# A change to a kernel

A Trainium2 kernel in Tile for eight cores. Each change is traced through the code before it is run; then its result is given, and at the end why.

## The inputs

From the reference program:

~~~python
D_MODEL = 1024
BATCH = 1
SEQ = 512
DEPTH = 2
GRID_W = 64
CTX_LEN = 256
EPS = 1e-6
CONV_DIM = 512
CONV_K = 31
MLSTM_HEADS = 4
MLSTM_DIM = 1024
MLSTM_HEAD_DIM = MLSTM_DIM // MLSTM_HEADS
MLSTM_CHUNK = 64
M_INIT = -1e30
ATTN_HEADS = 8
ATTN_KV_HEADS = 2
ATTN_GROUP = ATTN_HEADS // ATTN_KV_HEADS
ATTN_HEAD_DIM = 64
ATTN_DIM = ATTN_HEADS * ATTN_HEAD_DIM
KV_DIM = ATTN_KV_HEADS * ATTN_HEAD_DIM
Q_BLOCK = 128
ROPE_THETA = 10000.0
D_FF = 2816
FFN_CONV_K = 3
N_BRANCH = 3
IN_SIZES = (2 * CONV_DIM, 3 * MLSTM_DIM, MLSTM_DIM, 4 * MLSTM_HEADS, ATTN_DIM, KV_DIM, KV_DIM, N_BRANCH * D_MODEL)
N_IN = sum(IN_SIZES)
kernel_name = "hybrid_conv_mlstm_gqa_prefix_dit_block"
_drawn_inputs = setup_float32
def setup_float32(seed: int = 0) -> dict:
    key = jax.random.key(0)
    ks = jax.random.split(key, 32)
    f32 = jnp.float32
    D = D_MODEL
    L = DEPTH
    def nrm(i, shape, scale):
        return jax.random.normal(ks[i], shape, f32) * scale
    fb = jnp.linspace(3.0, 6.0, MLSTM_HEADS, dtype=f32)
    zh = jnp.zeros((MLSTM_HEADS,), f32)
    gate_base = jnp.concatenate([zh, fb, zh, fb])
    return {
        "x": nrm(0, (BATCH, SEQ, D), 1.0),
        "c": nrm(1, (BATCH, D), 1.0),
        "ctx": nrm(2, (BATCH, CTX_LEN, D), 1.0),
        "c_ctx": nrm(3, (D,), 1.0),
        "ada_w": nrm(4, (L, D, 6 * D), 0.5 * D ** -0.5),
        "ada_b": nrm(5, (L, 6 * D), 0.02),
        "norm1_w": 1.0 + nrm(6, (L, D), 0.02),
        "norm2_w": 1.0 + nrm(7, (L, D), 0.02),
        "w_in": nrm(8, (L, D, N_IN), D ** -0.5),
        "branch_gate_b": nrm(9, (L, N_BRANCH * D), 0.02),
        "conv_dw_w": nrm(10, (L, CONV_K, CONV_DIM), CONV_K ** -0.5),
        "conv_dw_b": nrm(11, (L, CONV_DIM), 0.02),
        "conv_ln_w": 1.0 + nrm(12, (L, CONV_DIM), 0.02),
        "conv_ln_b": nrm(13, (L, CONV_DIM), 0.02),
        "w_conv_out": nrm(14, (L, CONV_DIM, D), CONV_DIM ** -0.5),
        "mlstm_gate_b": gate_base + nrm(15, (L, 4 * MLSTM_HEADS), 0.1),
        "mlstm_norm_w": 1.0 + nrm(16, (L, MLSTM_DIM), 0.02),
        "w_mlstm_out": nrm(17, (L, MLSTM_DIM, D), MLSTM_DIM ** -0.5),
        "q_norm_w": 1.0 + nrm(18, (L, ATTN_HEAD_DIM), 0.02),
        "k_norm_w": 1.0 + nrm(19, (L, ATTN_HEAD_DIM), 0.02),
        "w_attn_out": nrm(20, (L, ATTN_DIM, D), ATTN_DIM ** -0.5),
        "w_out": nrm(21, (L, D, D), D ** -0.5),
        "ffn_w_up": nrm(22, (L, D, 2 * D_FF), D ** -0.5),
        "ffn_conv_w": nrm(23, (L, FFN_CONV_K, 2 * D_FF), FFN_CONV_K ** -0.5),
        "ffn_conv_b": nrm(24, (L, 2 * D_FF), 0.02),
        "ffn_w_down": nrm(25, (L, D_FF, D), D_FF ** -0.5),
    }
def setup_float32(seed=0):
    import zlib
    import numpy as np
    out = dict(_drawn_inputs(seed))
    spreads = {}
    factors = {'norm1_w': 7.08,
     'norm2_w': 6.32,
     'branch_gate_b': 8.0,
     'conv_dw_b': 8.0,
     'conv_ln_w': 8.0,
     'conv_ln_b': 8.0,
     'mlstm_norm_w': 8.0,
     'q_norm_w': 8.0,
     'k_norm_w': 8.0,
     'ffn_conv_b': 6.809}
    for name, (base, spread) in spreads.items():
        noise = np.random.default_rng([zlib.crc32(name.encode()), seed]).standard_normal(out[name].shape)
        drawn = base * np.exp(spread * noise) if base else spread * noise
        out[name] = jnp.asarray(drawn.astype(out[name].dtype))
    for name, factor in factors.items():
        out[name] = (out[name] * factor).astype(out[name].dtype)
    return out
def setup_inputs():
    return {k: jnp.asarray(v).astype(jnp.bfloat16) for k, v in setup_float32(0).items()}
~~~

## The kernel

This version passes the check below. Parts that the changes do not touch are left out, as marked.

~~~python
import numpy as np
import ml_dtypes
import concourse.bass as bass
from concourse import mybir
BF = mybir.dt.bfloat16
H = mybir.dt.float16
F32 = mybir.dt.float32
ACTF = mybir.ActivationFunctionType
ALU = mybir.AluOpType
AXX = mybir.AxisListType.X
RG = [list(range(8))]
ALL8 = ("core_a", "core_b", "hbm")
EPS = 1e-6
P = 128
# ... lines 15 to 17 left out
R_BGB, R_LNW, R_LNB, R_CDB, R_DW, R_MN = 0, 3, 7, 11, 12, 43
NB = 44
F_W, F_B, NF = 0, 18, 24
C_Q, C_K, C_V, C_AV, C_G, C_AQ, C_AK, C_CA, C_CG, C_MO, C_BG = (
# ... lines 22 to 32 left out
def _constants():
    i = np.arange(P)
    ident = np.eye(P, dtype=np.float32)
# ... lines 36 to 63 left out
def kernel(tc, ins, outs):
    nc = tc.nc
    V, G, T = nc.vector, nc.gpsimd, nc.tensor
# ... lines 67 to 74 left out
    with es:
        es.enter_context(nc.allow_low_precision(reason="16-bit stages feeding 16-bit matmuls"))
        cp = es.enter_context(tc.sbuf_pool(name="const", bufs=1))
        wp = es.enter_context(tc.sbuf_pool(name="weights", bufs=1))
        ap_ = es.enter_context(tc.sbuf_pool(name="acts", bufs=1))
        rp = es.enter_context(tc.sbuf_pool(name="rot", bufs=2))
        psA = es.enter_context(tc.psum_pool(name="psA", bufs=3))
        psB = es.enter_context(tc.psum_pool(name="psB", bufs=2))
        psM = es.enter_context(tc.psum_pool(name="psM", bufs=3))
        def pa(name="pa"):
            return psA.tile([P, 512], F32, name=name, tag="A")
        def pb(name="pb"):
            return psB.tile([P, 512], F32, name=name, tag="B")
        def pm(name="pm"):
            return psM.tile([P, 512], F32, name=name, tag="M")
# ... lines 90 to 94 left out
        def v8(ap, n):
            return ap.rearrange("p (r t) -> p r t", t=n)
        nosync = mybir.DependencyInfo(mybir.DependencyClass.NoSync, mybir.DependencyReason.DATA)
        class Act:
            load, phase = None, []
            def _do(self, i):
                if self.load is not None:
                    tc.add_manual_dep(i.ins, self.load.ins.name, nosync, reason="table order")
                self.phase.append(i)
                return i
            def table(self, name):
                i = nc.scalar.preload_act_table_set(name)
                for j in self.phase:
                    tc.add_manual_dep(i.ins, j.ins.name, nosync, reason="table order")
                self.load, self.phase = i, []
            def activation(self, out, in_, func, **k):
                i = nc.scalar.activation(out, in_, func, **k)
                return self._do(i) if func in (ACTF.Exp, ACTF.Ln, ACTF.Tanh, ACTF.Silu) else i
            def copy(self, *a, **k):
                return nc.scalar.copy(*a, **k)
        S = Act()
        def set_log():
            S.table("natural_log_exp_and_others")
        def set_exp():
            S.table("exp_and_others")
        def set_silu():
            S.table("silu_and_others")
        def after(first, then):
            tc.add_manual_dep(then.ins, first.ins.name,
                              mybir.DependencyInfo(mybir.DependencyClass.Sync, mybir.DependencyReason.DATA),
                              reason="keep weight loads out of the exchange")
        class Queue:
            last = None
            def dma_start(self, **k):
                i = nc.sync.dma_start(**k)
                if self.last is not None:
                    tc.add_manual_dep(i.ins, self.last.ins.name, nosync, reason="load order")
# ... lines 132 to 134 left out
        wib = {}
# ... lines 136 to 175 left out
        def load_win(l):
            t = wp.tile([P, 8, C_MO], BF, name=f"wi{l}", tag="wi")
            wi[l] = t
            def ld(c0, n, off):
                return win_piece(l, t, c0, n, off)
            h = pid // 2
            kv = pid // 4
            first = ld(C_CA, 64, pid * 64)
            ld(C_CG, 64, pid * 64 + 512)
            g = wp.tile([P, 8, 16], BF, name=f"wg{l}", tag="wg")
            wg16[l] = g
            SP.dma_start(out=g[:], in_=ins["w_in"][l][:, 5120:5136].rearrange("(k p) n -> p k n", p=P))
            ld(C_V, 128, pid * 128 + 3072)
            ld(C_AV, 64, kv * 64 + 5776)
            second = ld(C_AQ, 64, pid * 64 + 5136)
            if l == 0:
                SP.dma_start(out=cf[:], in_=d_f32[:, :])
                SP.dma_start(out=cs16[:], in_=d_cs[:, :])
            ld(C_AK, 64, kv * 64 + 5648)
            ld(C_Q, 256, h * 256 + 1024)
            ld(C_K, 256, h * 256 + 2048)
            return first, second
        def load_wib(l):
            t = wp.tile([P, 8, 512], BF, name=f"wib{l}", tag="wib")
# ... lines 200 to 215 left out
        def load_ffn(l):
            wu[l] = wp.tile([P, 8, 704], BF, name=f"wu{l}", tag="wu")
            for h in range(2):
                d = SP.dma_start(out=wu[l][:, :, 352 * h:352 * h + 352],
                                 in_=ins["ffn_w_up"][l][:, bass.ds(pid * 352 + 2816 * h, 352)].rearrange("(k p) n -> p k n", p=P))
            wd[l] = wp.tile([P, 3, 1024], BF, name=f"wd{l}", tag="wd")
            SP.dma_start(out=wd[l][:, 0:2, :],
                         in_=ins["ffn_w_down"][l][bass.ds(pid * 352, 256), :].rearrange("(k p) n -> p k n", p=P))
            SP.dma_start(out=wd[l][0:96, 2, :], in_=ins["ffn_w_down"][l][bass.ds(pid * 352 + 256, 96), :])
            return d
# ... lines 226 to 228 left out
        xn = ap_.tile([96, 1024], BF, name="xn", tag="rs")
        sel = cp.tile([P, 4], F32, name="sel")
        gb16 = cp.tile([P, 2, 16], BF, name="gb16")
        for l in range(2):
            vb[l] = cp.tile([NB, P], BF, name=f"vb{l}")
            V.memset(vb[l][:], 0.0)
            vf[l] = cp.tile([NF, P], BF, name=f"vf{l}")
# ... lines 236 to 238 left out
        nc.scalar.dma_start(out=xn[0:32], in_=ins["ctx"][0])
        nc.scalar.dma_start(out=xn[32:96], in_=ins["x"][0])
# ... lines 241 to 244 left out
        gbf = ins["mlstm_gate_b"].rearrange("l n -> (l n)").unsqueeze(0).broadcast_to([P, 32])
        SP.dma_start(out=gb16[:].rearrange("p l n -> p (l n)"), in_=gbf)
        win0 = load_win(0)
        load_wib(0)
        load_vf(0)
        ident, eye2, rot, bones, ones = (cb[:, 0:128], cb[:, 128:192], cb[:, 192:320], cb[:, 320:448], cb[:, 448:576])
        identf, tri, msk = cf[:, 0:128], (cf[:, 128:256], cf[:, 256:384]), (cf[:, 384:512], cf[:, 512:640])
# ... lines 252 to 264 left out
        car = cp.tile([1, 64], F32, name="car")
        G.memset(car[:], -1e30)
        NU = 416
        ub = cp.tile([P, NU], H, name="ub")
        G.memset(ub[:], 0.0)
        avt = cp.tile([P, 6, 66], H, name="avt")
        G.memset(avt[:], 1.0)
        vv = cp.tile([P, 6, 130], H, name="vv")
        G.memset(vv[:], 1.0)
        identh = cp.tile([P, P], H, name="identh")
        V.tensor_copy(identh[:], ident)
        kta = cp.tile([P, 768], H, name="kta")
        G.memset(kta[:], 1.0)
        qta = cp.tile([P, 768], H, name="qta")
        xt = cp.tile([P, 8, 96], F32, name="xt")
        pst = psA.tile([P, 8, 96], BF, name="pst", tag="A")
        for k in range(8):
            T.transpose(pst[:, k, :], xn[0:96, k * P:(k + 1) * P], ident[0:96, 0:96])
        V.tensor_copy(xt[:], pst[:])
        vta, vt, vtf, wdg, mods, A1, A2, gbs = {}, {}, {}, {}, {}, {}, {}, {}
        def rsqrt_act(out, in_, scale):
            S.activation(out, in_, ACTF.Ln, bias=eps[0:in_.shape[0], :], scale=scale)
            S.activation(out, out, ACTF.Exp, scale=-0.5)
        def prep_va(l, anchor=None):
            n = NA
            ps = psA.tile([P, P], BF, name="psva", tag="A")
            i = T.transpose(ps[:, 0:n], va[l][0:n, :], ident[0:n, 0:n])
            if anchor is not None:
                tc.add_manual_dep(i.ins, anchor.ins.name, nosync, reason="not before")
# ... lines 294 to 304 stand in the diff
            t = cp.tile([P, NB], F32, name=f"vt{l}")
            vt[l] = t
            i = V.tensor_copy(t[:], ps[:, 0:NB])
            if behind is not None:
                tc.add_manual_dep(i.ins, behind.ins.name, nosync, reason="not before")
            V.tensor_scalar(t[:, R_BGB:R_BGB + 3], t[:, R_BGB:R_BGB + 3], 0.5, None, ALU.mult)
            V.tensor_scalar(t[:, R_MN:R_MN + 1], t[:, R_MN:R_MN + 1], 0.5, None, ALU.mult)
            w2 = cp.tile([P, 17, 2], BF, name=f"w2{l}")
            V.memset(w2[:], 0.0)
            for p, q, a, n, tap in ((0, 0, 1, 15, 1), (0, 1, 1, 16, 0), (1, 0, 0, 16, 0), (1, 1, 1, 15, 1)):
                V.tensor_scalar(w2[64 * p:64 * p + 64, a:a + n, q], t[0:64, R_DW + tap:R_DW + tap + 2 * n - 1:2], 0.5, None,
                                ALU.mult)
            wdg[l] = cp.tile([P, 34, 64], BF, name=f"wdg{l}", tag="wdg")
            V.tensor_tensor(wdg[l][:], bcast(eye2, 1, 34), bcast(w2[:].rearrange("p s q -> p (s q)"), 2, 64), ALU.mult)
        def prep_gates(l):
            tmp = rp.tile([P, 8, 4, 4], F32, name="gtmp", tag="w512", bufs=2)
            V.tensor_tensor(tmp[:].rearrange("p k a h -> p (k a) h"),
                            wg16[l][:].rearrange("p k (a h) -> p (k a) h", h=4),
                            bcast(sel[:], 1, 32), ALU.mult)
            V.tensor_reduce(wi[l][:, :, C_G:C_G + 4], tmp[:], AXX, ALU.add)
            tmp2 = rp.tile([P, 4, 4], F32, name="gtmp2")
            V.tensor_tensor(tmp2[:], gb16[:, l].rearrange("p (a h) -> p a h", h=4), bcast(sel[:], 1, 4), ALU.mult)
            gbs[l] = cp.tile([P, 4], F32, name=f"gbs{l}")
            V.tensor_reduce(gbs[l][:], tmp2[:], AXX, ALU.add)
        def exchange(out, in_, stream=None, **kw):
            with tc.collective(replica_groups=RG, shared_outs=[out], sems=1, stream=stream) as cc:
                (recv,) = cc.sems
                inc = cc.remote_dma_broadcast_einops(out, in_, remote_sem=recv, **kw)
                cc.wait_inc(recv, inc, acquire=[out])
        silu = cp.tile([P, 8, 4], H, name="silu")
        def prep_silu():
# ... lines 336 to 338 left out
            S.activation(ce[:], ce[:], ACTF.Exp, scale=-1.0)
            V.tensor_scalar(ce[:], ce[:], 1.0, None, ALU.add)
            V.reciprocal(ce[:], ce[:])
            V.tensor_tensor(ce[:], cT, ce[:], ALU.mult)
            V.tensor_copy(silu[:, :, 0:2], ce[:])
            V.tensor_tensor(silu[:, :, 2:4], ce[:], silu[:, :, 0:2], ALU.subtract)
        def ada(l):
            ps = pa("psada")
            for i in range(6):
                for k in range(8):
                    T.matmul(ps[:, 4 * i:4 * i + 4], wa[l][:, k, i * P:(i + 1) * P], silu[:, k, :],
                             start=(k == 0), stop=(k == 7))
            ms = cp.tile([P, 6, 2], F32, name=f"ms{l}")
            p3 = ps[:, 0:24].rearrange("p (i v) -> p i v", v=4)
            V.tensor_tensor(ms[:], p3[:, :, 2:4], bcast(vta[l][:, A_ADAB:A_ADAB + 6], 2, 2), ALU.add)
            done = V.tensor_tensor(ms[:], ms[:], p3[:, :, 0:2], ALU.add)
            gm = cp.tile([P, 8, 12], F32, name=f"gm{l}")
            exchange(gm[:], ms[:].rearrange("p i v -> p (i v)"), stream="m", repeat="R p f -> S p R f")
            return gm, done
        def prep_mods(l, gm):
            m = gm[:].rearrange("p r w -> p (r w)").rearrange("p (c k v) -> p c k v", c=6, k=8)
            mods[l] = m
            for D, c, r in ((A1, 1, A_N1), (A2, 4, A_N2)):
                D[l] = cp.tile([P, 8, 2], F32, name=f"A{c}{l}")
                V.scalar_tensor_tensor(D[l][:], m[:, c], 1.0, bcast(vta[l][:, r:r + 8], 2, 2), ALU.add, ALU.mult)
        def norm_gather(l, which, t0, late_mod=False):
            Tn = 96 - t0
            A, shc = ((A1, 0), (A2, 3))[which - 1]
            segs = [(0, 32 - t0, Tn)] + ([(1, 0, 32)] if t0 == 0 else [])
            g = ap_.tile([P, 8, 8, Tn], H, name=f"G{which}{l}", tag="g")
            sq = rp.tile([P, 8, 96], BF, name="sq", tag="b96", bufs=3)
            ps = pa("psn")
            for hf in range(2):
                hs = slice(4 * hf, 4 * hf + 4)
                S.activation(sq[:, hs, 0:Tn], xt[:, hs, t0:96], ACTF.Square)
                for k in range(4 * hf, 4 * hf + 4):
                    T.matmul(ps[:, 0:Tn], ones, sq[:, k, 0:Tn], start=(k == 0), stop=(k == 7))
            r = rp.tile([P, 96], F32, name="rn")
            rsqrt_act(r[:, 0:Tn], ps[:, 0:Tn], 1.0 / 1024)
            xa = ap_.tile([P, 8, 96], F32, name=f"xa{which}{l}", tag="rs")
            if late_mod:
                V.tensor_tensor(xa[:], xt[:], bcast(r[:], 1, 8), ALU.mult)
            src = xa[:, :, 0:Tn] if late_mod else xt[:, :, t0:96]
            for v, a, b in segs:
                V.tensor_tensor(xa[:, :, a:b], src[:, :, a:b], bcast(A[l][:, :, v], 2, b - a), ALU.mult)
            if not late_mod:
                V.tensor_tensor(xa[:, :, 0:Tn], xa[:, :, 0:Tn], bcast(r[:, 0:Tn], 1, 8), ALU.mult)
            hs_ = rp.tile([P, 8, Tn], H, name=f"hs{Tn}", tag="b96", bufs=3)
            for v, a, b in segs:
                done = V.tensor_tensor(hs_[:, :, a:b], xa[:, :, a:b], bcast(mods[l][:, shc, :, v], 2, b - a), ALU.add)
            exchange(g[:], hs_[:], repeat="R p k t -> S p R k t")
            return g, done
# ... lines 391 to 393 left out
        gm, done = ada(0)
        after(done, win0[0])
        prep_mods(0, gm)
        g_first, done = norm_gather(0, 1, 0, True)
# ... lines 398 to 407 left out
        def layer(l, g):
            want = l == 0
            t0 = 0 if want else 32
            Tn = 96 - t0
            xs, cs_ = slice(32 - t0, Tn), slice(0, 32 - t0)
            W = wi[l]
# ... lines 414 to 422 left out
            pmm = [None]
            def proj(c0, n, do_c=True, px_=pm, pc_=pm):
                Wt = W
                if c0 >= C_MO:
                    Wt, c0 = wib[l], c0 - C_MO
                px = px_("px")
                for k in range(8):
                    T.matmul(v8(px[0:n, :], 64), Wt[:, k, c0:c0 + n], g[:, :, k, 32:96], start=(k == 0), stop=(k == 7))
                pc = None
                if do_c:
                    pc = pc_("pc")
                    for k in range(8):
                        pmm[0] = T.matmul(v8(pc[0:n, 0:256], 32), Wt[:, k, c0:c0 + n], g[:, :, k, 0:32], start=(k == 0), stop=(k == 7))
                return px, pc
            rx = ap_.tile([P, 8, 6, Tn], H, name=f"rx{l}", tag="q23")
            prep_gates(l)
            set_exp()
            px, pc = proj(C_CA, 128, want)
# ... lines 441 to 469 left out
            for pr in range(3):
                ps = pm("psvg")
                for j in range(2):
                    b = pr * 2 + j
                    for k in range(8):
                        mm = T.matmul(ps[:, 196 * j:196 * j + 196], gl[k][:, b * P:(b + 1) * P], W[:, k, C_V:C_V + 196], start=(k == 0), stop=(k == 7))
# ... lines 476 to 479 left out
            anchors = [mm]
# ... lines 481 to 499 left out
            fc = ap_.tile([P, 2, 6], F32, name=f"fc{l}", tag="fc")
# ... lines 501 to 517 left out
            mr = ap_.tile([64, P], F32, name=f"mr{l}", tag="mr")
            V.tensor_scalar(mr[:], loc[:], cc_[:, 0:1], None, ALU.max)
            mbt = ap_.tile([P, 2, 768], F32, name=f"mb{l}", tag="mb")
            mb = [mbt[:, d, :] for d in range(2)]
# ... lines 522 to 534 left out
            V.tensor_tensor(b[:], p3[:], sinT, ALU.mult)
            V.tensor_tensor(qta[0:64, 256:768], a[0:64], b[0:64], ALU.add)
            V.tensor_tensor(kta[0:64, 256:768], a[64:128], b[64:128], ALU.add)
            V.tensor_copy(qta[0:64, 0:256], ay[1][0:64, 0:256])
            V.tensor_copy(kta[0:64, 0:256], ay[1][64:128, 0:256])
            core = ap_.tile([P, 6144], H, name=f"core{l}", tag="gl")
            snd = core[:, 0:16 * Tn].rearrange("p (r b t) -> p r b t", r=8, b=2)
# ... lines 542 to 544 left out
            ptx = ap_.tile([P, 2, 6, 512], H, name=f"PTx{l}", tag="q01")
            def conv_diag():
                for _, o, n, tt, tn in segs:
                    ps = pm("pcv")
                    m = n // 2
                    for j in range(17):
                        T.matmul(ps[:, 0:m], wdg[l][:, 2 * j:2 * j + 2, :].rearrange("p q c -> p (q c)"),
                                 ub[:, o + j - 8:o + j - 8 + m], start=(j == 0), stop=(j == 16))
                    for q in range(2):
                        S.activation(snd[0:64, :, 0, tt][:, :, q:tn:2], v8(ps[64 * q:64 * q + 64, 0:m], tn // 2), ACTF.Identity,
                                     bias=vt[l][64 * q:64 * q + 64, R_CDB:R_CDB + 1])
                exchange(rx[0:64, :, 0, :], snd[0:64, :, 0, :], stream="c", rearrange="R p S t -> S p R t")
            conv_diag()
            nm = ap_.tile([P, 6], F32, name=f"nm{l}", tag="nm")
            for qb in range(0 if want else 2, 6):
                p1 = pb("s1")
                T.matmul(p1[:, 0:256], qta[0:64, qb * P:(qb + 1) * P], kta[0:64, 0:256], start=True, stop=True)
                V.reduce_max(nm[:, qb:qb + 1], p1[:, 0:256], AXX)
                if qb >= 2:
                    p2 = pb("s2")
                    T.matmul(p2[:], qta[0:64, qb * P:(qb + 1) * P], kta[0:64, 256:768], start=True, stop=True)
                    t = rp.tile([P, 1], F32, name="nm2")
                    V.reduce_max(t[:], p2[:], AXX)
                    V.tensor_tensor(nm[:, qb:qb + 1], nm[:, qb:qb + 1], t[:], ALU.max)
            for lo, nb in ((256, 4), (0, 2)) if want else ((256, 4),):
                pr_ = pb("pnm")
                for j in range(nb):
                    T.transpose(pr_[0:1, j * P:(j + 1) * P], nm[:, lo // P + j:lo // P + j + 1], identf)
                V.tensor_scalar(qta[64:65, lo:lo + nb * P], pr_[0:1, 0:nb * P], -1.0, None, ALU.mult)
            def attention(lo, nb):
                n = nb * P
                kbs = 6 if lo else 2
                pe = []
                for kb in range(kbs):
                    p1 = pb("sT")
                    T.matmul(p1[:, 0:n], kta[0:65, kb * P:(kb + 1) * P], qta[0:65, lo:lo + n], start=True, stop=True)
                    e = (pe_x if lo else pe_c)[:, kb, :]
                    S.activation(e[:, 0:n], p1[:, 0:n], ACTF.Exp)
                    pe.append(e)
                po = pb("po")
                for i in range(nb):
                    for kb in range(kbs):
                        T.matmul(po[:, 65 * i:65 * i + 65], pe[kb][:, i * P:(i + 1) * P], avt[:, kb, 0:65],
                                 start=(kb == 0), stop=(kb == kbs - 1))
                p3 = po[:, 0:65 * nb].rearrange("p (i c) -> p i c", c=65)
                rd = rp.tile([P, 4], F32, name="rd")
                V.reciprocal(rd[:, 0:nb], p3[:, :, 64])
                ao = rp.tile([P, 4, 64], H, name="ao", tag="b512", bufs=6)
                V.tensor_tensor(ao[:, 0:nb, :], p3[:, :, 0:64], bcast(rd[:, 0:nb], 2, 64), ALU.mult)
                pt_ = psB.tile([P, 512], H, name="pat", tag="B")
                for i in range(nb):
                    T.transpose(pt_[0:64, i * P:(i + 1) * P], ao[:, i, :], identh[:])
                tt, tn = (xs, 64) if lo else (cs_, 32)
                S.copy(snd[64:128, :, 0, tt], v8(pt_[0:64, 0:n], tn))
            attention(256, 4)
# ... lines 600 to 632 stand in the diff
                n = nq * P
                q0 = lo // P
                for sb in range(q0 + nq):
                    i = sb - q0
                    for d in range(2):
                        bias = aa[:, d, sb:sb + 1]
                        o = PT[lo](d, sb)
                        if i < 0:
                            S.activation(o[:, 0:n], mb[d][:, lo:lo + n], ACTF.Exp, scale=-1.0, bias=bias)
                            continue
                        dg = rp.tile([P, P], F32, name="dg", tag="dg", bufs=4)
                        V.scalar_tensor_tensor(dg[:], mb[d][:, lo + i * P:lo + (i + 1) * P], bias, msk[d], ALU.subtract, ALU.max)
                        S.activation(o[:, i * P:(i + 1) * P], dg[:], ACTF.Exp, scale=-1.0)
# ... lines 646 to 698 stand in the diff
            V.tensor_scalar(mu[:, 0:Tn], ps[:, 0:Tn], 1.0 / 512, None, ALU.mult)
            xc = rp.tile([P, 4, 96], F32, name="xc", tag="t96", bufs=4)
            for j in range(2):
# ... lines 702 to 708 stand in the diff
            rsqrt_act(rl[:, 0:Tn], ps[:, 0:Tn], 1.0 / 512)
            V.tensor_tensor(xc[:, :, 0:Tn], xc[:, :, 0:Tn], bcast(rl[:, 0:Tn], 1, 4), ALU.mult)
            V.tensor_tensor(xc[:, :, 0:Tn], xc[:, :, 0:Tn], bcast(vt[l][:, R_LNW:R_LNW + 4], 2, Tn), ALU.mult)
            V.tensor_tensor(xc[:, :, 0:Tn], xc[:, :, 0:Tn], bcast(vt[l][:, R_LNB:R_LNB + 4], 2, Tn), ALU.add)
            zc = rp.tile([P, 4, 96], F32, name="zc", tag="t96", bufs=4)
            V.tensor_scalar(zc[:, :, 0:Tn], xc[:, :, 0:Tn], -40.0, None, ALU.max)
            S.activation(zc[:, :, 0:Tn], zc[:, :, 0:Tn], ACTF.Exp, scale=-1.0)
            S.activation(zc[:, :, 0:Tn], zc[:, :, 0:Tn], ACTF.Ln, bias=1.0)
# ... lines 717 to 742 stand in the diff
            def branch(pool, w, k0, nk, src, half):
                ps = pool("br")
                for j in range(4):
                    c0 = (half * 4 + j) * P
                    for r in range(nk):
                        T.matmul(ps[:, j * Tn:(j + 1) * Tn], w[:, k0 + r, c0:c0 + P], src[:, r, 0:Tn],
                                 start=(r == 0), stop=(r == nk - 1))
                return ps
            def gated(ps, half, i):
                t = rp.tile([P, 4, 96], F32, name=f"mt{i}", tag="t96", bufs=4)
                V.tensor_tensor(t[:, :, 0:Tn], ps[:, 0:4 * Tn].rearrange("p (j t) -> p j t", j=4),
                                rx[:, half * 4:half * 4 + 4, 3 + i, :], ALU.mult)
                return t
            bra = [branch(pb, wca[l], 0, 4, at, half) for half in range(2)]
            brc = [branch(pm, wca[l], 4, 4, yc, half) for half in range(2)]
            hm = rx[:, :, 1, :].bitcast(BF)
            sq = rp.tile([P, 8, 96], BF, name="sqm", tag="b96", bufs=3)
            V.tensor_tensor(sq[:, :, 0:Tn], hm, hm, ALU.mult)
            y = ap_.tile([P, 8, 96], F32, name=f"ym{l}", tag="rs")
            V.tensor_tensor(y[:, :, 0:Tn], hm, rx[:, :, 2, :], ALU.mult)
            ps = pa("psm")
            for r in range(8):
                T.matmul(ps[:, (r // 2) * Tn:(r // 2 + 1) * Tn], ones, sq[:, r, 0:Tn], start=(r % 2 == 0), stop=(r % 2 == 1))
            rm = rp.tile([P, 4, 96], F32, name="rm", tag="t96", bufs=4)
            rsqrt_act(rm[:, :, 0:Tn], ps[:, 0:4 * Tn].rearrange("p (h t) -> p h t", h=4), 1.0 / 256)
            ymb = rp.tile([P, 8, 96], H, name="ymb", tag="b96", bufs=3)
            y4 = y[:].rearrange("p (h j) t -> p h j t", j=2)
            m4 = ymb[:].rearrange("p (h j) t -> p h j t", j=2)
            for j in range(2):
                V.tensor_tensor(m4[:, :, j, 0:Tn], y4[:, :, j, 0:Tn], rm[:, :, 0:Tn], ALU.mult)
            mg = rp.tile([P, 8, 96], H, name="mg", tag="b96", bufs=3)
            brm = [branch(pa, wml[l], 0, 8, ymb, half) for half in range(2)]
            part = []
            for half in range(2):
                ta, tb_ = gated(bra[half], half, 2), gated(brc[half], half, 0)
                V.tensor_tensor(ta[:, :, 0:Tn], ta[:, :, 0:Tn], tb_[:, :, 0:Tn], ALU.add)
                part.append(ta)
            for half in range(2):
                tm = gated(brm[half], half, 1)
                V.tensor_tensor(mg[:, half * 4:half * 4 + 4, 0:Tn], tm[:, :, 0:Tn], part[half][:, :, 0:Tn], ALU.add)
            def residual(ps, half, c):
                p4 = ps[:, 0:4 * Tn].rearrange("p (j t) -> p j t", j=4)
                hs = slice(half * 4, half * 4 + 4)
                t = rp.tile([P, 4, 96], F32, name="rst", tag="t96", bufs=4)
                for v, s in ((0, xs), (1, cs_)):
                    if s.stop > s.start:
                        V.tensor_tensor(t[:, :, s], p4[:, :, s], bcast(mods[l][:, c, hs, v], 2, s.stop - s.start), ALU.mult)
# ... lines 790 to 799 stand in the diff
            act = [act01[:, 0, :], act01[:, 1, :], act2[:, 0, :]]
            fsegs = [(256, 512, xs, 64)] + ([(0, 256, cs_, 32)] if want else [])
            gated_load = want
            for i in range(3):
                n = P if i < 2 else 96
                if i != 1:
                    full = ap_.tile([P, 2, 768], F32, name=f"fy{i}{l}", tag="mb")
                    bufs = {256: [full[:, h_, 256:768] for h_ in range(2)], 0: [full[:, h_, 0:256] for h_ in range(2)]}
                else:
                    half_ = ap_.tile([P, 768], F32, name=f"fyc{l}", tag="rs")
                    bufs = {256: [rp.tile([P, 512], F32, name=f"fyx{hh}", tag="w512", bufs=2) for hh in range(2)],
                            0: [half_[:, 0:256], half_[:, 256:512]]}
                for lo, w, tt, tn in fsegs:
                    ys = []
                    for hh in range(2):
                        ps = pa("psu")
                        for k in range(8):
                            c0 = hh * 352 + i * P
                            got = T.matmul(v8(ps[0:n, 0:w], tn), wu[l][:, k, c0:c0 + n], g2[:, :, k, tt], start=(k == 0), stop=(k == 7))
                            if gated_load:
                                after(got, load_wib(1))
                                load_wca(1)
                                load_wml(1)
                                gated_load = False
                        y = bufs[lo][hh]
                        cw = F_W + (hh * 3 + i) * 3
                        S.activation(y[0:n, 0:w], ps[0:n, 0:w], ACTF.Identity, scale=vtf[l][0:n, cw + 1:cw + 2],
                                     bias=vtf[l][0:n, F_B + hh * 3 + i:F_B + hh * 3 + i + 1])
                        V.scalar_tensor_tensor(y[0:n, 1:w], ps[0:n, 0:w - 1], vtf[l][0:n, cw:cw + 1], y[0:n, 1:w],
                                               ALU.mult, ALU.add)
                        V.scalar_tensor_tensor(y[0:n, 0:w - 1], ps[0:n, 1:w], vtf[l][0:n, cw + 2:cw + 3], y[0:n, 0:w - 1],
                                               ALU.mult, ALU.add)
                        ys.append(y)
                    S.activation(ys[1][0:n, 0:w], ys[1][0:n, 0:w], ACTF.Silu)
                    V.tensor_tensor(act[i][0:n, lo:lo + w], ys[0][0:n, 0:w], ys[1][0:n, 0:w], ALU.mult)
            snd2 = ap_.tile([P, 2, 8, 4, Tn], BF, name=f"snd2{l}", tag="q01")
            rx2 = ap_.tile([P, 2, 8, 4, Tn], BF, name=f"rx2{l}", tag="q23")
            for p in range(2):
                for j in range(4):
                    c0 = (p * 4 + j) * P
                    for lo, w, tt, tn in fsegs:
                        ps = (pm, pb)[j % 2]("psd")
                        for i in range(3):
                            n = P if i < 2 else 96
                            T.matmul(ps[:, 0:w], wd[l][0:n, i, c0:c0 + P], act[i][0:n, lo:lo + w], start=(i == 0), stop=(i == 2))
                        if lo:
                            S.copy(snd2[:, p, :, j, xs], v8(ps[:, 0:w], 64))
                        else:
                            V.tensor_copy(snd2[:, p, :, j, cs_], v8(ps[:, 0:w], 32))
                exchange(rx2[:, p], snd2[:, p], stream="ca"[p], rearrange="R p S b t -> S p R b t")
            set_log()
            if not want:
                os_ = ap_.tile([64, 2, 512], BF, name="os", tag="rs")
                og = wp.tile([64, 2, 8, 512], BF, name="og", tag="X0")
            for p in range(2):
                ps = pa("pss")
                for r in range(8):
                    T.matmul(ps[:, 0:4 * Tn], ident, rx2[:, p, r].rearrange("p b t -> p (b t)"), start=(r == 0), stop=(r == 7))
                residual(ps, p, 5)
                if not want:
                    ps = pb("pso2")
                    for j in range(4):
                        T.transpose(ps[0:64, j * P:(j + 1) * P], xt[:, p * 4 + j, 32:96], identf)
                    V.tensor_copy(os_[:, p, :], ps[0:64, :])
                    exchange(og[:, p], os_[:, p, :], stream="gh"[p], repeat="R p f -> S p R f")
# ... lines 865 to 867 left out
~~~

## The check

Each version is built for the chip and then run in the instruction-level simulator with its race detector on. The run must end, and the outputs must be finite and agree with the reference within bounds. A version can fail by a data race, a semaphore race, a deadlock, NaN or inf, wrong values, a read of memory that it has not written, or a refusal by the build. The simulator fills memory that was never written with NaN and refuses most reads of bytes that still belong to an earlier tile. Tile gives a tile its slot at its first write; tiles of one tag take their slots in the order in which the code first writes them, while other ready work may be reordered; a deadlock over slots is found when the kernel is built.

## Change 1, to the kernel above

~~~diff
--- before.py
+++ after.py
@@ -294,11 +294,12 @@
             vta[l] = cp.tile([P, NA], F32, name=f"vta{l}")
             V.tensor_copy(vta[l][:, 0:n], ps[:, 0:n])
             V.tensor_scalar(vta[l][0:64, A_QK:A_QK + 1], vta[l][0:64, A_QK:A_QK + 1], 0.125, None, ALU.mult)
-        def prep_vf(l):
+        def prep_vf(l, behind):
             ps = psA.tile([P, P], BF, name="psvf", tag="A")
             T.transpose(ps[:, 0:NF], vf[l][:], ident[0:NF, 0:NF])
             vtf[l] = cp.tile([P, NF], F32, name=f"vtf{l}")
-            V.tensor_copy(vtf[l][:], ps[:, 0:NF])
+            i = V.tensor_copy(vtf[l][:], ps[:, 0:NF])
+            tc.add_manual_dep(i.ins, behind.ins.name, nosync, reason="not before")
         def prep_vb(l, behind=None):
             ps = psA.tile([P, P], BF, name="psvb", tag="A")
             T.transpose(ps[:, 0:NB], vb[l][:], ident[0:NB, 0:NB])
@@ -600,33 +601,6 @@
             if want:
                 attention(0, 2)
             exchange(rx[64:128, :, 0, :], snd[64:128, :, 0, :], stream="a", rearrange="R p S t -> S p R t")
-            qt = ap_.tile([P, 2, 768], H, name=f"qt{l}", tag="qt")
-            kt = ap_.tile([P, 2, 768], H, name=f"kt{l}", tag="kt")
-            def project_q(j):
-                px, pc = proj(C_Q + 128 * j, 128, want)
-                S.copy(qt[:, j, 256:768], px[:])
-                if want:
-                    S.copy(qt[:, j, 0:256], pc[:, 0:256])
-            def project_k(j):
-                px, pc = proj(C_K + 128 * j, 128)
-                anchors.append(pmm[0])
-                (S.copy if j == 0 else V.tensor_copy)(kt[:, j, 256:768], px[:])
-                S.copy(kt[:, j, 0:256], pc[:, 0:256])
-            project_q(0)
-            project_q(1)
-            project_k(0)
-            psm = pa("psmt")
-            T.transpose(psm[:, 0:64], mr[:], identf[0:64, 0:64])
-            emc = ap_.tile([P, 2, 6], F32, name=f"emc{l}", tag="emc")
-            V.tensor_tensor(emc[:], psm[:, 0:64].rearrange("p (d w) -> p d w", d=2)[:, :, 0:6], fc[:], ALU.add)
-            V.tensor_scalar(emc[:], emc[:], -80.0, None, ALU.max)
-            S.activation(emc[:], emc[:], ACTF.Exp, scale=-1.0)
-            project_k(1)
-            if want:
-                prep_va(1, anchors[-1])
-                gm1 = ada(1)[0]
-                load_ffn(0)
-                load_win(1)
             PT = {}
             def weights(lo, nq, tile_):
                 PT[lo] = lambda d, sb: tile_[:, d, sb]
@@ -646,53 +620,26 @@
                         oa, ob = ((i + 1) * P, n) if d == 0 else (0, i * P)
                         if ob > oa:
                             S.activation(o[:, oa:ob], mb[d][:, lo + oa:lo + ob], ACTF.Exp, scale=-1.0, bias=bias)
-            def scores(lo, nq):
-                n = nq * P
-                q0 = lo // P
-                for sb in range(q0 + nq):
-                    p1 = pa("ms")
-                    for j in range(2):
-                        T.matmul(p1[:, 0:n], kt[:, j, sb * P:(sb + 1) * P], qt[:, j, lo:lo + n], start=(j == 0), stop=(j == 1))
-                    i = sb - q0
-                    for d in range(2):
-                        a, b = (0, n) if i < 0 else ((i * P, n) if d == 0 else (0, (i + 1) * P))
-                        o = PT[lo](d, sb)[:, a:b]
-                        V.tensor_tensor(o, p1[:, a:b], o, ALU.mult)
-            reads = []
-            def readout(lo, nq):
-                q0 = lo // P
-                pt_ = psB.tile([P, 512], BF, name="pht", tag="B")
-                for i in range(nq):
-                    tb = q0 + i
-                    ps = pa("num")
-                    for d in range(2):
-                        if d == 0:
-                            sbs = list(range(tb + 1))
-                        elif lo:
-                            sbs = [0, 1] + list(range(tb, 6))
-                        else:
-                            sbs = list(range(tb, 2))
-                        for sb in sbs:
-                            mm = T.matmul(ps[:, 129 * d:129 * d + 129], PT[lo](d, sb)[:, i * P:(i + 1) * P], vv[:, sb, 0:129],
-                                     start=(sb == sbs[0]), stop=(sb == sbs[-1]))
-                    dn = rp.tile([P, 2], F32, name="dnm", bufs=4)
-                    V.scalar_tensor_tensor(dn[:], ps[:, 128:258:129], -1.0, emc[:, :, tb], ALU.mult, ALU.max)
-                    V.tensor_tensor(dn[:], dn[:], ps[:, 128:258:129], ALU.max)
-                    V.reciprocal(dn[:], dn[:])
-                    h0 = rp.tile([P, P], F32, name="h0", tag="dg", bufs=4)
-                    S.activation(h0[:], ps[:, 0:128], ACTF.Copy, scale=dn[:, 0:1])
-                    h1 = rp.tile([P, P], BF, name="h1", bufs=2)
-                    V.scalar_tensor_tensor(h1[:], ps[:, 129:257], dn[:, 1:2], h0[:], ALU.mult, ALU.add)
-                    T.transpose(pt_[:, i * P:(i + 1) * P], h1[:], ident)
-                reads.append(mm)
-                tt, tn = (xs, 64) if lo else (cs_, 32)
-                V.tensor_copy(snd[:, :, 1, tt].bitcast(BF), v8(pt_[:, 0:nq * P], tn))
             weights(256, 4, ptx[:])
             if want:
                 weights(0, 2, pt_c)
-            sndg = ap_.tile([P, 8, 4, Tn], H, name=f"sndg{l}", tag="mb")
-            scores(256, 4)
-            ps = pm("psl")
+            qt = ap_.tile([P, 2, 768], H, name=f"qt{l}", tag="qt")
+            kt = ap_.tile([P, 2, 768], H, name=f"kt{l}", tag="kt")
+            def project_q(j):
+                px, pc = proj(C_Q + 128 * j, 128, want)
+                S.copy(qt[:, j, 256:768], px[:])
+                if want:
+                    S.copy(qt[:, j, 0:256], pc[:, 0:256])
+            def project_k(j):
+                px, pc = proj(C_K + 128 * j, 128)
+                anchors.append(pmm[0])
+                (S.copy if j == 0 else V.tensor_copy)(kt[:, j, 256:768], px[:])
+                S.copy(kt[:, j, 0:256], pc[:, 0:256])
+            project_q(0)
+            project_q(1)
+            project_k(0)
+            project_k(1)
+            ps = pa("psl")
             for r in range(8):
                 T.matmul(ps[:, 0:Tn], ones[0:64, :], rx[0:64, r, 0, :], start=(r == 0), stop=(r == 7))
             mu = rp.tile([P, 96], F32, name="mu")
@@ -702,7 +649,7 @@
                 V.tensor_tensor(xc[64 * j:64 * j + 64, :, 0:Tn], rx[0:64, j:8:2, 0, :], bcast(mu[0:64, 0:Tn], 1, 4), ALU.subtract)
             sq = rp.tile([P, 4, 96], BF, name="sqc", tag="b96", bufs=3)
             S.activation(sq[:, :, 0:Tn], xc[:, :, 0:Tn], ACTF.Square)
-            ps = pm("psl2")
+            ps = pa("psl2")
             for r in range(4):
                 T.matmul(ps[:, 0:Tn], ones, sq[:, r, 0:Tn], start=(r == 0), stop=(r == 3))
             rl = rp.tile([P, 96], F32, name="rl")
@@ -717,26 +664,136 @@
             S.activation(zc[:, :, 0:Tn], zc[:, :, 0:Tn], ACTF.Exp, scale=-1.0)
             yc = rp.tile([P, 4, 96], H, name="yc", tag="yc", bufs=1)
             V.tensor_tensor(yc[:, :, 0:Tn], xc[:, :, 0:Tn], zc[:, :, 0:Tn], ALU.mult)
+            set_exp()
+            psm = pa("psmt")
+            T.transpose(psm[:, 0:64], mr[:], identf[0:64, 0:64])
+            emc = ap_.tile([P, 2, 6], F32, name=f"emc{l}", tag="emc")
+            V.tensor_tensor(emc[:], psm[:, 0:64].rearrange("p (d w) -> p d w", d=2)[:, :, 0:6], fc[:], ALU.add)
+            V.tensor_scalar(emc[:], emc[:], -80.0, None, ALU.max)
+            S.activation(emc[:], emc[:], ACTF.Exp, scale=-1.0)
             if want:
-                scores(0, 2)
-                readout(0, 2)
-            readout(256, 4)
-            exchange(rx[:, :, 1, :], snd[:, :, 1, :], stream="h", rearrange="R p S t -> S p R t")
-            set_exp()
+                prep_va(1, anchors[-1])
+                gm1 = ada(1)[0]
+                load_ffn(0)
+                load_win(1)
+            class Order:
+                last = None
+                def __call__(self, fn, *a, **k):
+                    i = fn(*a, **k)
+                    if self.last is not None:
+                        tc.add_manual_dep(i.ins, self.last.ins.name, nosync, reason="matmul order")
+                    self.last = i
+                    return i
+            po_ = Order()
+            def score(lo, nq, sb):
+                n = nq * P
+                q0 = lo // P
+                p1 = pa("ms")
+                for j in range(2):
+                    po_(T.matmul, p1[:, 0:n], kt[:, j, sb * P:(sb + 1) * P], qt[:, j, lo:lo + n], start=(j == 0), stop=(j == 1))
+                i = sb - q0
+                for d in range(2):
+                    a, b = (0, n) if i < 0 else ((i * P, n) if d == 0 else (0, (i + 1) * P))
+                    o = PT[lo](d, sb)[:, a:b]
+                    V.tensor_tensor(o, p1[:, a:b], o, ALU.mult)
+            hb = {}
+            def read(tb):
+                lo = 0 if tb < 2 else 256
+                i = tb - lo // P
+                ps = pa("num")
+                for d in range(2):
+                    if d == 0:
+                        sbs = list(range(tb + 1))
+                    elif lo:
+                        sbs = [0, 1] + list(range(tb, 6))
+                    else:
+                        sbs = list(range(tb, 2))
+                    for sb in sbs:
+                        po_(T.matmul, ps[:, 129 * d:129 * d + 129], PT[lo](d, sb)[:, i * P:(i + 1) * P], vv[:, sb, 0:129],
+                            start=(sb == sbs[0]), stop=(sb == sbs[-1]))
+                dn = rp.tile([P, 2], F32, name="dnm", bufs=4)
+                V.scalar_tensor_tensor(dn[:], ps[:, 128:258:129], -1.0, emc[:, :, tb], ALU.mult, ALU.max)
+                V.tensor_tensor(dn[:], dn[:], ps[:, 128:258:129], ALU.max)
+                V.reciprocal(dn[:], dn[:])
+                h0 = rp.tile([P, P], F32, name="h0", tag="dg", bufs=4)
+                S.activation(h0[:], ps[:, 0:128], ACTF.Copy, scale=dn[:, 0:1])
+                hb[tb] = rp.tile([P, P], BF, name="h1", bufs=4)
+                V.scalar_tensor_tensor(hb[tb][:], ps[:, 129:257], dn[:, 1:2], h0[:], ALU.mult, ALU.add)
+            hp = {}
+            def turn(*tbs):
+                for tb in tbs:
+                    lo = 0 if tb < 2 else 256
+                    if lo not in hp:
+                        hp[lo] = psB.tile([P, 512], BF, name="pht", tag="B")
+                    i = tb - lo // P
+                    po_(T.transpose, hp[lo][:, i * P:(i + 1) * P], hb[tb][:], ident)
+                    if tb in (1, 5):
+                        tt, tn = (xs, 64) if lo else (cs_, 32)
+                        V.tensor_copy(snd[:, :, 1, tt].bitcast(BF), v8(hp[lo][:, 0:8 * tn], tn))
+            def gate(i, part):
+                bias = 0.0 if i == 0 else vt[l][:, R_BGB + i - 1:R_BGB + i]
+                w = vt[l][:, R_MN:R_MN + 1] if i == 0 else 0.5
+                lo, n, tt, tn = ((32, 512, xs, 64), (0, 256, cs_, 32))[part]
+                ps = pm("pg")
+                for k in range(8):
+                    po_(T.matmul, v8(ps[:, 0:n], tn), wib[l][:, k, 128 * i:128 * i + 128], g[:, :, k, lo:lo + tn],
+                        start=(k == 0), stop=(k == 7))
+                o = sndg[:, :, i, tt]
+                S.activation(o, v8(ps[:, 0:n], tn), ACTF.Tanh, scale=0.5, bias=bias)
+                V.tensor_scalar(o, o, w, w, ALU.mult, ALU.add)
+            def send_h():
+                exchange(rx[:, :, 1, :], snd[:, :, 1, :], stream="h", rearrange="R p S t -> S p R t")
+            def send_mo():
+                exchange(rx[:, :, 2, :], sndg[:, :, 0, :], stream="c", rearrange="R p S t -> S p R t")
+            sndg = ap_.tile([P, 8, 4, Tn], H, name=f"sndg{l}", tag="mb")
+            for sb in range(3):
+                score(256, 4, sb)
+            if want:
+                gate(0, 0)
+                score(256, 4, 3)
+                gate(0, 1)
+                score(256, 4, 4)
+                gate(1, 0)
+                score(256, 4, 5)
+                score(0, 2, 0)
+                score(0, 2, 1)
+                gate(1, 1)
+                read(2)
+                read(3)
+                read(4)
+                gate(2, 0)
+                turn(2, 3)
+                read(5)
+                read(0)
+                read(1)
+                turn(4)
+                gate(2, 1)
+                turn(5, 0, 1)
+                send_h()
+                send_mo()
+                gate(3, 0)
+                gate(3, 1)
+            else:
+                gate(0, 0)
+                score(256, 4, 3)
+                score(256, 4, 4)
+                gate(1, 0)
+                score(256, 4, 5)
+                gate(2, 0)
+                read(2)
+                read(3)
+                read(4)
+                turn(2)
+                read(5)
+                turn(3, 4)
+                gate(3, 0)
+                turn(5)
+                send_h()
+                send_mo()
+            exchange(rx[:, :, 3:6, :], sndg[:, :, 1:4, :], stream="g", rearrange="R p S b t -> S p R b t")
             at = rp.tile([P, 4, 96], H, name="at", tag="b96", bufs=3)
             for j in range(2):
                 V.tensor_copy(at[64 * j:64 * j + 64, :, 0:Tn], rx[64:128, j:8:2, 0, :])
-            for i in range(4):
-                px, pc = proj(C_MO + 128 * i, 128, want, pm, pm)
-                bias = 0.0 if i == 0 else vt[l][:, R_BGB + i - 1:R_BGB + i]
-                S.activation(sndg[:, :, i, xs], v8(px[:], 64), ACTF.Tanh, scale=0.5, bias=bias)
-                if want:
-                    S.activation(sndg[:, :, i, cs_], v8(pc[:, 0:256], 32), ACTF.Tanh, scale=0.5, bias=bias)
-                w = vt[l][:, R_MN:R_MN + 1] if i == 0 else 0.5
-                V.tensor_scalar(sndg[:, :, i, :], sndg[:, :, i, :], w, w, ALU.mult, ALU.add)
-                if i == 0:
-                    exchange(rx[:, :, 2, :], sndg[:, :, 0, :], stream="c", rearrange="R p S t -> S p R t")
-            exchange(rx[:, :, 3:6, :], sndg[:, :, 1:4, :], stream="g", rearrange="R p S b t -> S p R b t")
             set_log()
             if want:
                 prep_mods(1, gm1)
@@ -790,10 +847,10 @@
                 V.tensor_tensor(xt[:, hs, t0:96], xt[:, hs, t0:96], t[:, :, 0:Tn], ALU.add)
             for half in range(2):
                 residual(branch(pa, wo[l], 0, 8, mg, half), half, 2)
-            g2, _ = norm_gather(l, 2, t0)
-            prep_vf(l)
+            g2, done = norm_gather(l, 2, t0)
+            prep_vf(l, done)
             if want:
-                prep_vb(1)
+                prep_vb(1, done)
             set_silu()
             act01 = ap_.tile([P, 2, 768], BF, name=f"act01{l}", tag="qt")
             act2 = ap_.tile([P, 1, 768], BF, name=f"act2{l}", tag="kt")
~~~

### Trace

**1. The hunks in order.**
- `prep_vf(l, behind)`: its `V.tensor_copy` gets a nosync edge; PSUM tag A, `vtf`.
- The block after the attention exchange: `qt`/`kt`, the projections, `psmt`/`emc` and the layer-1 preparation leave their place.
- `scores`/`readout`/`reads` are removed. `weights` now precedes the projections. `psl` and `psl2` go from tag M to tag A.
- After `yc`: `set_exp()`, `emc`, layer-1 preparation, `Order`, `score`, `read`, `turn`, `gate`, the interleaved schedule, and exchanges "h", "c", "g". `h1` goes from 2 to 4 buffers, and two `pht` tiles use tag B.
- `norm_gather(l, 2, t0)` now keeps `done` for `prep_vf` and `prep_vb(1)`.

**2. The `behind` edges.**
Does `done` exist, and can the edge form a cycle? `norm_gather` returns `g, done`, where `done` is the last `V.tensor_tensor` into `hs_`. The copy of `psvf` is a later instruction on the same engine. `psvf` holds one A slot until then, and `hs_` needs nothing from `psvf`: `psn`, its only A tile, was written earlier and is read by `rsqrt_act`. No cycle. `prep_vb` already took `behind`. The only printed `prep_vf` call is updated.

**3. Removed names.**
Does anything still need `reads`, `scores` or `readout`? Old lines 717 to 742 and 790 to 799 are complete in the diff, and none uses them afterwards. `anchors[-1]` is read after `project_k(1)` appends `pmm[0]`, which `do_c=True` sets.

**4. Activation tables.**
Could an Ln run under the exp set? `rsqrt_act(rl...)` and the `zc` Ln stand before the new `set_exp()`, and all are in `phase`, so the load waits for them. The set they run under is chosen in left-out lines, but its place relative to them does not move. After the load come `emc` (Exp) and the gates (Tanh). The Trainium skill's table-set section puts both in `exp_and_others`. `set_log()` follows after the "g" exchange and waits for the Tanh instructions.

The `h0` Copy is untracked; the skill calls copy a filler present in every set.

**5. The `mb` tag.**
Does `sndg` overwrite `mbt` while `weights` reads it? Both `weights` calls stand before the first `gate`. The first write of `sndg` is the Tanh of `gate(0, 0)`, and the slot is released by the last `mb` reads. Those reads depend on `mb`, `aa`, `msk` and the PT tiles, never on a gate. The wait resolves.

**6. `qt`, `kt` and `load_win(1)`.**
`qt` is written after `weights`; its earlier occupant in layer 1 is `act01` of layer 0, already finished with. `load_win(1)` reuses the single `wi` slot. Every printed read of `W` (C_CA, C_V, C_Q, C_K) precedes it in code. The gates read `wib[l]`, whose reload `load_wib(1)` is issued in the FFN, after the gates, so the slot is free by then.

**7. Gate shapes.**
Part 0 with `want`: `lo, n, tt, tn` = 32, 512, `xs`=32:96, 64. The rhs `g[:, :, k, 32:96]` is [P, 8, 64], 512 columns, one bank. Part 1: 0:32 gives [P, 8, 32] and 256 columns into `cs_`=0:32. In layer 1 `xs`=0:64 and only part 0 runs, which fills all of `Tn`=64. The weight columns 128·i equal the old `C_MO + 128 * i` less `C_MO`.

`V.tensor_scalar(o, o, w, w, mult, add)` gives w·tanh + w on each half, as before on the whole. With `want` all eight (i, part) pairs are called; without it, i = 0..3. No byte of `sndg` is left unwritten.

**8. Score coverage.**
With `want`: sb 0, 1, 2, then 3, 4, 5 for lo=256, then (0, 2) with sb 0, 1, all before `read(2)`. Without: sb 0, 1, 2, 3, 4, 5, then `read(2)`. Does a read need a block not yet multiplied? `read(2)` with d=1 uses sb 0, 1, 2..5; all done. For d=0 and tb=4, sb 0..4: sb=4 has i=2 and region 256:512, and the read takes columns 256:384, inside it. For d=1, tb=4, sb=5: region 0:512, read 256:384, inside. At tb=0, d=1 uses sb 0, 1, both multiplied. Data order comes from tracked dependencies in any case.

**9. h1 slots (4).**
`want`: read(2)→s0, read(3)→s1, read(4)→s2, `turn(2, 3)` reads s0 and s1, read(5)→s3, read(0)→s0, read(1)→s1. The transposes that free s0 and s1 precede those matmuls in the `Order` chain, so read(0) does not wait on a later link. Then `turn(4)` and `turn(5, 0, 1)`. The other branch uses only four tiles: s0..s3. With only two buffers the `h1` write of read(4) would have waited on `turn(2, 3)`, whose transposes are chained behind read(4)'s matmuls but not behind that write: a delay, not a cycle; four avoid it. The added space is 2×256 bytes per partition; the total cannot be formed.

**10. PSUM slots against the chain.**
Tag A (3): `ms` is freed by two VectorE multiplies that need PT only. `num` is freed by `dn`, `h0` and `h1`; `h1` needs its slot, shown free. At `turn(2, 3)`, `num` for 2, 3, 4 needs only ScalarE and VectorE work. Tag M (3): `pg` is freed by its Tanh, which needs `sndg`. Tag B (2): `pht` for 256 is first written at `turn(2...)`, and `pht` for 0 at `turn(0)`, two tiles in two slots. The earlier `sT`/`po`/`pat` tiles are freed by attention's own reads, and `bra` takes B later. Could `psl` in tag A block scores for ever? It waits for stream "c", sent in `conv_diag` before. No cycle.

**11. Transposes and accumulation in shared banks.**
Each `num` bank holds group d=0 in columns 0:129, then d=1 in 129:258. The second group's start clears bits, not data, and d=0 is complete by then; `Order` keeps that sequence. `pht` transposes are bf16 at offsets i·128 with 128 columns, even and word-aligned, and never accumulate. The copy at tb=5 reads 8·64=512 columns, blocks 2..5 all turned. At tb=1 it reads 256 columns, blocks 0 and 1. Both halves of `snd[:, :, 1, :]` are written before `send_h()`; in layer 1 `xs` is the whole of `Tn`.

**12. Exchanges.**
The order was c (conv), a, m, h, c, g; it is still c, a, m, h, c, g. Does a gate write what a send reads? `gate(3, 0)` after `send_mo()` writes index 3, while the send reads index 0. The "g" exchange follows all four gates. `rx` destinations 1, 2 and 3:6 are disjoint. Every core runs the same program, so the streams pair alike; no receive wait sits ahead of the send that a peer needs.

**13. Rotating tags.**
`b96` (3): `sqc`, `at`, `sqm`, `ymb`, `mg`, the same sequence as before. `t96`: `xc` and `zc` come before `mt`/`rm`, unchanged. `dg` (4): the `weights` tiles, then `h0`, each freed by one later instruction. `emc` is written before the first `read`, from `psm` and `fc`, both complete.

**14. Weighing.**
No step left a fault. The riskiest new access is the `h1` write of `read(0)` into the slot that `hb[2]` held while the matmuls are chained. It is closed by `turn(2, 3)` standing before `read(5)` with `bufs=4`. The left-out table choice and SBUF total remain small risks. The forecast is that the version passes.

Verdict before the run: it passes the check (chance of passing: 88 in 100).

### Result

The version passed the check.

## Why change 1 passed

A near version read memory that it had not written, or went out of bounds:

~~~text
concourse.bass_interp.WorkerFailure: Worker process crashed during simulation: 2 (exit code 1), 4 (exit code 1), 5 (exit code 1), 6 (exit code 1), 7 (exit code 1), 8 (exit code 1)
Worker 2 raised RuntimeError: Attempt to read data for sbuf tensor core0_588 (id: 80) accessed memory that's potentially conflicting with
- gl0_370 (line 415, id: 55)
(The other workers' errors are in this exception's `raised`, and on stderr.)
~~~

From that version to this one:

~~~diff
--- before.py
+++ after.py
@@ -728,7 +728,7 @@
                     i = tb - lo // P
                     po_(T.transpose, hp[lo][:, i * P:(i + 1) * P], hb[tb][:], ident)
-                if tb in (1, 5):
-                    tt, tn = (xs, 64) if lo else (cs_, 32)
-                    V.tensor_copy(snd[:, :, 1, tt].bitcast(BF), v8(hp[lo][:, 0:8 * tn], tn))
+                    if tb in (1, 5):
+                        tt, tn = (xs, 64) if lo else (cs_, 32)
+                        V.tensor_copy(snd[:, :, 1, tt].bitcast(BF), v8(hp[lo][:, 0:8 * tn], tn))
             def gate(i, part):
                 bias = 0.0 if i == 0 else vt[l][:, R_BGB + i - 1:R_BGB + i]
~~~

The weakest place is `turn(5, 0, 1)` in layer 0, where one call finishes both `pht` tiles. The copy into `snd[:, :, 1, tt]` must run once for tb=5 (`xs`, 32:96) and once for tb=1 (`cs_`, 0:32). Here `if tb in (1, 5):` stands inside `for tb in tbs:`, so both copies run and every column that `send_h()` reads is written.

In the near version the test stood after the loop and saw only the last `tb`. `turn(5, 0, 1)` then copied only the tb=1 half; the tb=5 copy never ran, and no other call ends in 5 in that branch. Columns 32:96 of `snd[:, :, 1, :]` kept the bytes of `gl0`, since `core` takes tag "gl". The message names exactly that pair: tensor `core0_588` against `gl0_370`. The reading instruction is not named; the "h" exchange is the likely one. Layer 1 calls `turn(5)` alone, so its copy would have run even there (not run that far).

The rule comes from the check's text and the message: most reads of bytes that still belong to an earlier tile are refused.

On a chip. No chip run of this version is shown, and a pass in the simulator leaves that open.

The trace in hindsight. The forecast was right. Step 11 decided it: the copies at tb=5 and tb=1 give "Both halves of `snd[:, :, 1, :]`" before `send_h()`. It did not say that this needs the test inside the loop, and the last step named the `h1` slot as the riskiest access instead of the multi-block turn. The pass settles the SBUF total that step 14 kept open; step 4's table order partly rested on left-out lines.

To carry over. When a loop over blocks is folded into a helper that takes several blocks per call, check for each call with mixed arguments that the per-group completion step runs for every group, not only for the last loop value.
